# A change to a kernel

A Trainium2 kernel in raw Bass for eight cores. Each change is traced through the code before it is run; then its result is given, and at the end why.

## The inputs

From the reference program:

~~~python
D_MODEL = 1024
BATCH = 8
SEQ = 2048
DEPTH = 4
GRID_W = 64
HEAD_DIM = 64
N_Q_HEADS = 8
N_KV_HEADS = 2
Q_GROUP = N_Q_HEADS // N_KV_HEADS
ATTN_DIM = N_Q_HEADS * HEAD_DIM
KV_DIM = N_KV_HEADS * HEAD_DIM
Q_BLOCK = 128
ROPE_THETA = 10000.0
ROPE_AXIS_DIM = HEAD_DIM // 2
CONV_HEADS = 8
CONV_DIM = CONV_HEADS * HEAD_DIM
IN_DIM = ATTN_DIM + 2 * KV_DIM + 3 * CONV_DIM
MIX_DIM = ATTN_DIM + CONV_DIM
POOL_WINDOWS = (2, 4, 8, 16)
POOL_GROUP = D_MODEL // len(POOL_WINDOWS)
D_FF = 2816
N_EVEN = (DEPTH + 1) // 2
N_ODD = DEPTH // 2
RMS_EPS = 1e-6
kernel_name = "hybrid_attn_shortconv_pool_convffn_encoder"
def setup_inputs(seed: int = 0) -> dict:
    key = jax.random.key(seed)
    ks = jax.random.split(key, 12)
    f32 = jnp.float32
    x = jax.random.normal(ks[0], (BATCH, SEQ, D_MODEL), f32)
    norm_g = 1.0 + 0.05 * jax.random.normal(ks[1], (DEPTH, 4, D_MODEL), f32)
    mix_w_in = jax.random.normal(ks[2], (N_EVEN, D_MODEL, IN_DIM), f32) * D_MODEL ** -0.5
    q_norm_g = 1.0 + 0.05 * jax.random.normal(ks[3], (N_EVEN, HEAD_DIM), f32)
    k_norm_g = 1.0 + 0.05 * jax.random.normal(ks[4], (N_EVEN, HEAD_DIM), f32)
    sconv_w = jax.random.normal(ks[5], (N_EVEN, 3, CONV_DIM), f32) * 3 ** -0.5
    mix_w_out = jax.random.normal(ks[6], (N_EVEN, MIX_DIM, D_MODEL), f32) * MIX_DIM ** -0.5
    pool_w = jax.random.normal(ks[7], (N_ODD, len(POOL_WINDOWS), POOL_GROUP, POOL_GROUP), f32) * POOL_GROUP ** -0.5
    pool_scale = 1.0 + 0.1 * jax.random.normal(ks[8], (N_ODD, D_MODEL), f32)
    ffn_w_up = jax.random.normal(ks[9], (DEPTH, D_MODEL, 2 * D_FF), f32) * D_MODEL ** -0.5
    ffn_conv_w = jax.random.normal(ks[10], (DEPTH, 3, 2 * D_FF), f32) * 3 ** -0.5
    ffn_w_down = jax.random.normal(ks[11], (DEPTH, D_FF, D_MODEL), f32) * D_FF ** -0.5
    return {"x": x, "norm_g": norm_g, "mix_w_in": mix_w_in, "q_norm_g": q_norm_g,
            "k_norm_g": k_norm_g, "sconv_w": sconv_w, "mix_w_out": mix_w_out,
            "pool_w": pool_w, "pool_scale": pool_scale, "ffn_w_up": ffn_w_up,
            "ffn_conv_w": ffn_conv_w, "ffn_w_down": ffn_w_down}
~~~

## The kernel

This version passes the check below. Parts that the changes do not touch are left out, as marked.

~~~python
from contextlib import ExitStack
import math
import numpy as np
import concourse.bass as bass
import concourse.mybir as mybir
from concourse.bass_utils import run_bass_kernel_spmd
F32 = mybir.dt.float32
BF16 = mybir.dt.bfloat16
AF = mybir.ActivationFunctionType
ALU = mybir.AluOpType
S = 2048
D = 1024
NCH = 8
# ... lines 14 to 150 left out
class Sem:
    def __init__(self, name, book):
        self.name, self.book, self.handle, self.count = name, book, None, 0
    def event(self, n, keys):
        self.count += n
        for key in keys:
            had = self.book.at.get((self.name, key))
            if self.book.final:
                assert had == self.count, (self.name, key, had, self.count)
            else:
                assert had is None, (self.name, key)
            self.book.at[self.name, key] = self.count
class Engine:
    def __init__(self, e, book):
        self.e, self.book, self.got, self.pending, self.ins = e, book, {}, None, None
        self.now = 0
    def wait_ge(self, sem, key):
        value = self.book.value(sem, key)
        if value <= self.got.get(sem.name, 0):
            return
        self.got[sem.name] = value
        if self.e is None:
            return
        if self.pending:
            self.e.wait_ge(*self.pending)
        self.pending = (sem.handle, value)
# ... lines 177 to 182 left out
    def then_inc(self, sem, *keys, n=1):
        sem.event(n, keys)
        if sem.name == "pe_done":
            for key in keys:
                self.book.step[key] = self.now
        if self.e is not None:
            self.ins.then_inc(sem.handle, n)
    def mm(self, out, lhsT, rhs, start, stop):
        if self.e is not None:
            self.put(self.e.matmul(out, lhsT, rhs, start=start, stop=stop))
        return self
    def act(self, out, in_, func, bias=None, scale=1.0):
        if self.e is not None:
            kw = {} if bias is None else {"bias": bias}
            self.put(self.e.activation(out=out, in_=in_, func=func, scale=scale, **kw))
        return self
    def tt(self, out, in0, in1, op):
        if self.e is not None:
            self.put(self.e.tensor_tensor(out=out, in0=in0, in1=in1, op=op))
        return self
    def stt(self, out, in0, scalar, in1, op0, op1):
        if self.e is not None:
            self.put(self.e.scalar_tensor_tensor(out=out, in0=in0, scalar=scalar, in1=in1, op0=op0, op1=op1))
        return self
    def ts(self, out, in0, s1, op0, s2=None, op1=None):
        if self.e is not None:
            if op1 is None:
# ... lines 210 to 213 left out
    def copy(self, out, in_):
        if self.e is not None:
            self.put(self.e.tensor_copy(out=out, in_=in_))
        return self
    def memset(self, out, value):
        if self.e is not None:
            self.put(self.e.memset(out, value))
        return self
    def recip(self, out, in_):
        if self.e is not None:
            self.put(self.e.reciprocal(out=out, in_=in_))
        return self
    def absmax(self, out, in_):
        if self.e is not None:
            self.put(self.e.reduce_max(out=out, in_=in_, axis=mybir.AxisListType.X, apply_absolute_value=True))
        return self
    def swap16(self, out, in_):
        if self.e is not None:
# ... lines 232 to 234 left out
    def dma(self, out, in_):
        if self.e is not None:
            self.put(self.e.dma_start(out=out, in_=in_))
        return self
NW = 4
# ... lines 240 to 262 left out
    for n, (tt, j) in enumerate(queries):
# ... lines 264 to 288 left out
class Kernel:
    def __init__(self):
# ... lines 291 to 297 left out
        self.d_win = dt("w_in", [2, 9, 128, 2048], F32, kind="ExternalInput").ap()
# ... lines 299 to 319 left out
        self.w = [self.alloc(2048, BF16, "w") for _ in range(NW)]
# ... lines 321 to 362 left out
        self.book = Book()
        self.where, self.out_at, self.last, self.turn = {}, {}, {}, 0
# ... lines 365 to 388 left out
    def plan_weights(self):
        self.w_src, self.w_at = [], {}
        def item(key, src):
            self.w_at[key] = len(self.w_src)
            self.w_src.append(src)
        for li in range(DEPTH):
            if li % 2 == 0:
# ... lines 396 to 398 left out
                for one in FILLS:
                    w = self.fill_weights(li, one)
                    if w and w[0] not in self.w_at:
# ... lines 402 to 410 left out
            for r in range(3):
                for c in range(NFC):
                    item(("up", li, r, c), self.d_wup[li, c])
                for k in range(NFC // 2):
                    item(("dn", li, r, k), self.d_wdn[li, k])
    def fill_weights(self, li, one):
        if one[0] == "q":
            return ("q", li, one[1] * 2 + one[2] // 2), (one[2] % 2) * 1024
        if one[0] == "conv":
            n = 3 * one[2] + ("gate c", "conv in", "gate b").index(one[3])
            return ("c", li, one[1], 3 + n // 2), (n % 2) * 1024
        if one[0] == "out":
            return ("out", li, one[1], one[2] // 2), (one[2] % 2) * 1024
        return None
    def fill_ends(self, li):
        last = {}
        for n, one in enumerate(FILLS):
            w = self.fill_weights(li, one)
            if w:
                last[w[0]] = n
        return {n: self.w_used(key) for key, n in last.items()}
    def weight(self, key, lo, n):
        return self.w[self.w_at[key] % NW][:, lo:lo + n]
    def need_w(self, pe, key):
        n = self.w_at[key]
        pe.wait_ge(self.w_in[n % NW], ("w", n))
    def w_used(self, key):
        return ("w used", self.w_at[key])
    def build(self):
        nc, book = self.nc, self.book
        with ExitStack() as stack:
            self.pe_done = Sem("pe_done", book)
            self.act_done = Sem("act_done", book)
            self.dve_done = Sem("dve_done", book)
            self.pool_done = Sem("pool_done", book)
# ... lines 446 to 458 stand in the diff
                for s in sems:
                    s.count = 0
                for program in programs:
                    program(Engine(None, book))
            book.final = True
            for s in sems:
                s.count = 0
                s.handle = stack.enter_context(nc.semaphore(s.name))
            with nc.Block() as block:
                @block.tensor
                def _(e):
                    self.pe_program(Engine(e, book))
                @block.scalar
                def _(e):
                    self.act_program(Engine(e, book))
                @block.vector
                def _(e):
                    self.dve_program(Engine(e, book))
                @block.gpsimd
                def _(e):
                    self.pool_program(Engine(e, book))
                @block.sync
                def _(e):
                    self.sp_program(Engine(e, book))
# ... lines 483 to 489 stand in the diff
            if li % 2 == 0:
                if li:
                    self.pe_side.begin(self.pe_chain(pe, li - 1, 2))
                self.pe_attention(pe, li)
            for r in range(3):
                self.pe_window(pe, li, r)
        self.pe_side.begin(self.pe_chain(pe, DEPTH - 1, 2))
        self.pe_side.until(NEVER - 1)
    def act_program(self, act):
        self.act_side = Side()
        act.wait_ge(self.dve_done, "constants")
        for li in range(DEPTH):
            if li % 2 == 0:
                if li:
                    self.act_side.begin(self.act_chain(act, li - 1, 2))
                self.act_attention(act, li)
            if li == 0:
                act.wait_ge(self.prm_in[1], "prm")
            for r in range(3):
                self.act_window(act, li, r)
        self.act_side.begin(self.act_chain(act, DEPTH - 1, 2))
        self.act_side.until(NEVER - 1)
    def dve_program(self, dve):
        self.dve_side = Side()
        self.pair_user = [None, None]
        dve.memset(self.ones[:, :], 1.0).then_inc(self.dve_done, "c0")
        dve.memset(self.blk[:, :], 0.0).then_inc(self.dve_done, "c1")
        dve.wait_ge(self.dve_done, "c1")
        dve.memset(self.blk[0:64, 0:64], 1.0).then_inc(self.dve_done, "c2")
        dve.memset(self.blk[64:128, 64:128], 1.0).then_inc(self.dve_done, "c3")
        dve.memset(self.cst[:, 4:5], LOG_SCALE * math.log(2.0)).then_inc(self.dve_done, "c4")
        dve.memset(self.cst[:, 0:1], EPS).then_inc(self.dve_done, "constants")
        dve.wait_ge(self.prm_in[0], "prm")
        for li in range(DEPTH):
            if li % 2 == 0:
                if li:
                    self.dve_side.begin(self.dve_chain(dve, li - 1, 2))
                self.dve_attention(dve, li)
            for r in range(3):
                self.dve_window(dve, li, r)
        self.dve_side.begin(self.dve_chain(dve, DEPTH - 1, 2))
        self.dve_side.until(NEVER - 1)
    def pool_program(self, pool):
        self.pool_side = Side()
        self.w_next = 0
        for c in range(NCH):
            pool.memset(self.hT[:, c * self.HW + 14:c * self.HW + 16], 0.0)
            pool.memset(self.hT[:, c * self.HW + S + 16:c * self.HW + S + 18], 0.0)
        pool.then_inc(self.pool_done, "pads")
        for li in range(DEPTH):
            if li % 2 == 0:
                if li:
                    self.pool_side.begin(self.pool_chain(pool, li - 1, 2))
                self.pool_attention(pool, li)
            for r in range(3):
                self.pool_window(pool, li, r)
        self.pool_side.begin(self.pool_chain(pool, DEPTH - 1, 2))
        self.pool_side.until(NEVER - 1)
    def sp_program(self, sp):
        sp.dma(self.prm[:, 0:PL.early], self.d_prm[:, 0:PL.early]).then_inc(self.prm_in[0], "prm", n=16)
# ... lines 550 to 556 stand in the diff
        for li in range(0, DEPTH, 2):
            if li:
                self.sp_tables(sp, li, 0)
                self.sp_tables(sp, li, 1)
            for tt in range(4):
                self.sp_keys(sp, li, tt)
                self.sp_tables(sp, li, tt + 2)
            self.sp_tables(sp, li, 6)
            self.sp_tables(sp, li, 7)
        li = DEPTH - 1
        for r in range(3):
            t0, t1 = RANGES[1][r:r + 2]
            for d in range(NCH):
                self.x_ffn(sp, li, r, d)
                sp.dma(self.d_y[d][:, t0:t1], self.xt(d, t0, t1)).then_inc(self.y_out, ("y", r, d), n=16)
        sp.wait_ge(self.y_out, ("y", 2, NCH - 1))
        if sp.e is not None:
            sp.e.wait_ge(*sp.pending)
    def sp_tables(self, sp, li, use):
        t0 = TABLE_TILES[use] * 512
        if use >= 2:
            sp.wait_ge(self.dve_done, ("table used", li, use - 2))
        elif li:
            sp.wait_ge(self.pe_done, ("dn", li - 1, 2, 7))
        sp.dma(self.ct[use % 2][:, :], self.d_cos[:, t0:t0 + 512]).then_inc(self.cos_in[use % 2], ("cos", li, use), n=16)
        sp.dma(self.st[use % 2][:, :], self.d_sin[:, t0:t0 + 512]).then_inc(self.sin_in[use % 2], ("sin", li, use), n=16)
    def sp_keys(self, sp, li, tt):
        sp.wait_ge(self.dve_done, ("k", li, tt))
        t0, t1 = tt * 512, tt * 512 + 512
        for half in range(2):
# ... lines 587 to 592 stand in the diff
            if n >= NW:
                pool.wait_ge(self.pe_done, ("w used", n - NW))
            pool.dma(self.w[n % NW][:, :], self.w_src[n]).then_inc(self.w_in[n % NW], ("w", n), n=16)
            self.w_next += 1
    def acquire(self, pe, b):
        for sem, key in self.free[b]:
            pe.wait_ge(sem, key)
    def give(self, banks, sem, key):
        for b in banks:
            self.free[b] = ((sem, key),)
    def next_bank(self, pe):
        b = self.turn % 8
        self.turn += 1
        self.acquire(pe, b)
        return b
# ... lines 608 to 614 stand in the diff
        self.acquire(pe, 2 * s + 1)
        return s
    def pe_sum(self, pe, norm, n, sq):
        s = self.next_slot(pe)
        for p0, p1 in self.halves(n):
            for c in range(NCH):
# ... lines 621 to 627 stand in the diff
        act.act(out, sums, AF.Ln, bias=self.cst[:, 0:1], scale=scale).then_inc(self.act_done, ("ln", norm))
        act.wait_ge(self.act_done, ("ln", norm))
        act.act(out, out, AF.Exp, scale=-0.5).then_inc(self.act_done, ("root", norm))
    def act_root_wide(self, act, norm, n, out):
        self.act_root(act, norm, self.wide(self.where.get(norm, 0), n, 0, n), out[:, 0:n])
    def x_ffn(self, eng, li, r, d):
        if self.last_of(li, r) and d % 2 == 0:
            eng.wait_ge(self.dve_done, ("x ffn", li, r, d))
        else:
            eng.wait_ge(self.pool_done, ("x ffn", li, r, d))
    def last_of(self, li, r):
        return li % 2 == 1 and r == 2
    def x_mix(self, eng, li, part, d):
        if (li % 2 and d % 2 == 0) or (li % 2 == 0 and part < 2):
            eng.wait_ge(self.dve_done, ("x mix", li, part, d))
        else:
            eng.wait_ge(self.pool_done, ("x mix", li, part, d))
    def first_slot(self, li, r):
        return SPAN * (3 * li + r)
    def begin_chain(self, side, chain, tiles, li, r):
        if r:
            side.begin(chain(li, r - 1))
        elif li % 2:
            side.begin(chain(li - 1, 2))
        else:
            side.begin(tiles(li))
    def pe_window(self, pe, li, r):
        self.begin_chain(self.pe_side, lambda *k: self.pe_chain(pe, *k), lambda k: self.pe_tiles(pe, k), li, r)
        t0, t1 = RANGES[li % 2][r:r + 2]
        n, base = t1 - t0, self.first_slot(li, r)
        pe.wait_ge(self.dve_done, ("h", (li, 2, r if li % 2 else r + 1), NCH - 1))
        for c in range(NFC):
            w = ("up", li, r, c)
            self.need_w(pe, w)
            for half, what in ((0, "u"), (1, "g")):
# ... lines 663 to 671 left out
                self.where[what, li, r, c] = s
                self.give((2 * s, 2 * s + 1), self.dve_done, (what + " conv", li, r, c))
            self.pe_side.until(base + c)
        for d in range(NCH):
            s = self.next_slot(pe)
            for c in range(NFC):
# ... lines 678 to 680 left out
                pe.wait_ge(self.pool_done, ("act", li, r, c))
# ... lines 682 to 692 left out
            self.where["dn", li, r, d] = s
            self.give((2 * s, 2 * s + 1), self.act_done, ("ev", li, r, d))
            self.pe_side.until(base + NFC + d)
    def act_window(self, act, li, r):
# ... lines 697 to 699 left out
        for c in range(NFC + 1):
            if c < NFC:
                act.wait_ge(self.pe_done, ("u", li, r, c))
                if c >= 3:
                    act.wait_ge(self.pool_done, ("act", li, r, c - 3))
                else:
                    self.t_free(act, li, r, c)
                act.act(self.t[c % 3][:, 0:n], self.wide(self.where.get(("u", li, r, c), 0), n + 2, 1, n + 1), AF.Copy,
# ... lines 708 to 713 left out
            if c < NFC:
# ... lines 715 to 717 left out
                act.act(self.t[3 + c % 3][:, 0:n], self.wide(self.where.get(("g", li, r, c), 0), n + 2, 1, n + 1), AF.Copy,
# ... lines 719 to 721 left out
        for d in range(NCH):
# ... lines 723 to 725 left out
            act.act(self.ev[d][:, 0:n], self.wide(self.where.get(("dn", li, r, d), 0), n, 0, n), AF.Copy)
# ... lines 727 to 731 left out
    def t_free(self, act, li, r, k):
        if li % 2 == 0 and r == 0:
            return
        if r:
            act.wait_ge(self.pool_done, ("act", li, r - 1, NFC - 1))
        else:
            act.wait_ge(self.pool_done, ("act", li - 1, 2, NFC - 1))
# ... lines 739 to 751 left out
            return (li, 2, 3)
        k = (li, r - 1) if r else (li - 1, 2)
        if k[0] == DEPTH - 1:
            return (k[0], 3, k[1])
        return (k[0] + 1, 0, k[1])
    def dve_window(self, dve, li, r):
        self.begin_chain(self.dve_side, lambda *k: self.dve_chain(dve, *k), lambda k: self.dve_tiles(dve, k), li, r)
        t0, t1 = RANGES[li % 2][r:r + 2]
        n, base = t1 - t0, self.first_slot(li, r)
        for c in range(NFC):
            for half, what in ((0, "u"), (1, "g")):
                t = self.t[3 * half + c % 3][:, 0:n]
                s = self.where.get((what, li, r, c), 0)
                dve.wait_ge(self.act_done, (what + " mid", li, r, c))
                dve.stt(t, self.wide(s, n + 2, 0, n), self.pc(f"fcw{li}", half * NFC + c), t, ALU.mult, ALU.add)
                dve.then_inc(self.dve_done, (what + " left", li, r, c))
                dve.wait_ge(self.dve_done, (what + " left", li, r, c))
                dve.stt(t, self.wide(s, n + 2, 2, n + 2), self.pc(f"fcw{li}", 88 + half * NFC + c), t, ALU.mult, ALU.add)
                dve.then_inc(self.dve_done, (what + " conv", li, r, c))
            self.dve_side.until(base + c)
        self.dve_side.until(base + SPAN - 1)
    def pool_window(self, pool, li, r):
        self.begin_chain(self.pool_side, lambda *k: self.pool_chain(pool, *k), lambda k: self.pool_tiles(pool, k), li, r)
        t0, t1 = RANGES[li % 2][r:r + 2]
        n, base = t1 - t0, self.first_slot(li, r)
        if li % 2 == 0 and r == 1:
            pool.wait_ge(self.dve_done, ("x mix", li, 1, 7))
            pool.dma(self.wp[:, :], self.d_wpool[li // 2]).then_inc(self.wp_in, ("wp", li + 1), n=16)
        for c in range(NFC):
            pool.wait_ge(self.act_done, ("gelu", li, r, c))
            pool.wait_ge(self.dve_done, ("u conv", li, r, c))
# ... lines 783 to 789 stand in the diff
        self.pool_side.until(base + SPAN - 1)
    def chain_slots(self, li, r):
        k = 3 * li + r + 1
        return SPAN * k, RANGES[li % 2][r], RANGES[li % 2][r + 1]
    def pe_chain(self, pe, li, r):
        base, t0, t1 = self.chain_slots(li, r)
        nl, n = li + 1, t1 - t0
        yield base
        self.pe_sum(pe, (li, 3, r), n, self.sq)
        if nl == DEPTH:
            return
        yield base + 17
        self.pe_sum(pe, (nl, 0, r), AHEAD[r + 1] - AHEAD[r] if nl % 2 == 0 else n, self.sq)
        if nl % 2 == 0:
            return
        n = MIXED[r + 1] - MIXED[r]
        norm, s = (nl, 1, r), None
        for d in range(NCH):
            if d % 2 == 0:
                yield base + (22.5, 24, 25.5, 27)[d // 2]
            self.pe_map(pe, nl, r, d, 0)
            if d % 2:
                yield base + (23, 24.5, 26, 27.5)[d // 2]
                if s is None:
                    s = self.next_slot(pe)
                    self.held = s
                for c in (d - 1, d):
                    pe.wait_ge(self.act_done, ("sq", norm, c))
                    for p0, p1 in self.halves(n):
                        pe.mm(self.wide(s, n, p0, p1), self.ones[:, :], self.msq[c % 4][:, p0:p1], c == 0, c == NCH - 1)
                    if c < NCH - 1:
                        pe.then_inc(self.pe_done, ("part sum", norm, c))
        pe.then_inc(self.pe_done, ("sum", norm))
        self.where[norm], self.held = s, None
        self.give((2 * s, 2 * s + 1), self.act_done, ("ln", norm))
# ... lines 825 to 829 left out
    def pe_map(self, pe, li, r, d, again):
# ... lines 831 to 833 left out
        pe.wait_ge(self.wp_in, ("wp", li))
# ... lines 835 to 840 left out
        self.where["map", li, r, d, again] = s
# ... lines 842 to 845 left out
    def act_chain(self, act, li, r):
# ... lines 847 to 866 left out
        for d in range(NCH):
# ... lines 868 to 871 left out
            else:
                act.wait_ge(self.pool_done, ("act", *self.host(li, r), NFC - 1))
            s = self.where.get(("map", nl, r, d, 0), 0)
# ... lines 875 to 911 left out
    def dve_chain(self, dve, li, r):
# ... lines 913 to 944 left out
        for d in range(NCH):
            yield base + 28 + d * 0.1
            t = self.t[d % 6][:, 0:m1 - m0]
            s = self.where.get(("map", nl, r, d, 1), 0)
# ... lines 949 to 961 left out
    def dve_scale(self, dve, norm, c, t0, t1, root):
        dve.wait_ge(self.act_done, ("root", norm))
        dve.stt(self.ht(c, t0, t1), self.xt(c, t0, t1), self.pc(f"g{norm[0]}_{norm[1]}", c), root[:, 0:t1 - t0],
                ALU.mult, ALU.mult)
        dve.then_inc(self.dve_done, ("h", norm, c))
# ... lines 967 to 972 left out
    def dve_pooled(self, dve, li, r, c):
# ... lines 974 to 982 left out
        else:
            dve.wait_ge(self.pool_done, ("act", *self.host(li - 1, r), NFC - 3))
# ... lines 985 to 1008 left out
        if c == 2:
            dve.wait_ge(self.pool_done, ("act", *self.host(li - 1, r), NFC - 2))
# ... lines 1011 to 1033 left out
    def pool_chain(self, pool, li, r):
        base, t0, t1 = self.chain_slots(li, r)
        nl = li + 1
        for d in range(NCH):
            yield base + 2 + d
            if not (self.last_of(li, r) and d % 2 == 0):
                x = self.xt(d, t0, t1)
                pool.wait_ge(self.dve_done, ("ffn scaled", li, r, d))
                pool.tt(x, x, self.ev[d][:, 0:t1 - t0], ALU.add).then_inc(self.pool_done, ("x ffn", li, r, d))
# ... lines 1043 to 1045 left out
        for d in range(1, NCH, 2):
# ... lines 1047 to 1049 left out
            pool.tt(x, x, self.t[d % 6][:, 0:m1 - m0], ALU.add).then_inc(self.pool_done, ("x mix", nl, r, d))
# ... lines 1051 to 1060 left out
    def need_h(self, eng, li, tt):
        if li:
            eng.wait_ge(self.dve_done, ("h", (li, 0, 1 if tt < 2 else 2), NCH - 1))
        else:
            eng.wait_ge(self.dve_done, ("h", (0, 0, tt), NCH - 1))
    def pe_attention(self, pe, li):
        self.turn = self.ring % 4 * 2
# ... lines 1068 to 1070 left out
        for tt in range(EARLY[li]):
            self.pe_key(pe, li, tt, self.next_bank(pe))
            if li and tt == 0:
                self.pe_side.until(base)
                self.turn = self.ring % 4 * 2
# ... lines 1076 to 1085 left out
        if li:
            self.ring = (self.turn + 1) // 2
# ... lines 1088 to 1090 left out
        side.begin(self.pe_tile_sums(pe, li))
        credit, cost = 0.0, 0.0
        for i in range(0, len(STEPS) + LAG, 2):
            pe.now = i + 1
            if i == LATE_STEP:
                late = range(EARLY[li], 4)
                for tt in late:
                    self.acquire(pe, 6)
                    self.pe_key(pe, li, tt, 6)
                    self.acquire(pe, 7)
                    self.pe_value(pe, li, tt, 7)
                for tt in late:
                    b = 6 + tt % 2
                    self.acquire(pe, b)
                    self.pe_key_sum(pe, li, tt, b)
            if i < len(STEPS):
                self.pe_scores(pe, li, i)
                self.pe_scores(pe, li, i + 1)
                if i >= LATE_STEP:
                    credit = min(credit, 2) + 2 * RATE[li]
            while credit > 0 and cost is not None:
                cost = next(fill, NEVER)
                credit -= cost or 0
            if cost is None:
                cost = 0.0
            side.until(i + 1)
            if i >= LAG:
                self.pe_values(pe, li, i - LAG)
                self.pe_values(pe, li, i - LAG + 1)
        for _ in fill:
            pass
# ... lines 1122 to 1128 stand in the diff
            self.need_w(pe, w)
            self.acquire(pe, d % 4)
            for _ in self.mixed(pe, li, self.bank(d % 4), w, d, 3):
                pass
            self.pe_out_done(pe, li, 3, d, w)
            self.where["out", li, 3, d] = d % 4
            self.give((d % 4,), self.act_done, ("out ev", li, 3, d))
            if d == 3:
                self.acquire(pe, 4)
                for k in range(NCH):
                    pe.wait_ge(self.act_done, ("sq", (li, 1, 2), k))
                    pe.mm(self.bank(4), self.ones[:, :], self.osq[2][k][:, :], k == 0, k == NCH - 1)
                pe.then_inc(self.pe_done, ("sum", (li, 1, 2)))
                self.where[li, 1, 2] = 4
                self.give((4,), self.act_done, ("ln", (li, 1, 2)))
    def pe_tile_sum(self, pe, tt):
        b = self.next_bank(pe)
        for c in range(NCH):
            pe.wait_ge(self.act_done, ("sq", (0, 0, tt), c))
            pe.mm(self.bank(b), self.ones[:, :], self.hsq[tt % 2][c][:, :], c == 0, c == NCH - 1)
        pe.then_inc(self.pe_done, ("sum", (0, 0, tt)))
        self.where[0, 0, tt] = b
        self.give((b,), self.act_done, ("ln", (0, 0, tt)))
    def pe_key(self, pe, li, tt, b):
        w = ("kv", li)
        self.need_w(pe, w)
        self.need_h(pe, li, tt)
        for _ in self.project(pe, self.bank(b), w, 0, tt * 512):
            pass
        pe.then_inc(self.pe_done, ("k", li, tt))
        self.where["k", li, tt] = b
        self.give((b,), self.act_done, ("k mul", li, tt))
    def pe_value(self, pe, li, tt, b):
# ... lines 1162 to 1171 left out
        self.where["v", li, tt] = b
        self.give((b,), self.act_done, ("v", li, tt))
    def pe_key_sum(self, pe, li, tt, b):
# ... lines 1175 to 1177 left out
        self.where["k sum", li, tt] = b
        self.give((b,), self.act_done, ("ln", ("k", li, tt)))
    def pe_first_query(self, pe, li, b):
# ... lines 1181 to 1185 left out
        self.where["q", li, 0, 0] = b
        self.give((b,), self.act_done, ("q mul", li, 0, 0))
    def pe_query_sum(self, pe, li, tt, j, b):
# ... lines 1189 to 1191 left out
        self.where["q sum", li, tt, j] = b
        self.give((b,), self.act_done, ("ln", ("q", li, tt, j)))
    def pe_scores(self, pe, li, i):
# ... lines 1195 to 1198 left out
        pe.wait_ge(self.k_twice[kc // 4], ("k twice", li, kc // 4, 1))
# ... lines 1200 to 1223 left out
    def pe_fill(self, pe, li):
# ... lines 1225 to 1237 left out
        for n, one in enumerate(FILLS):
# ... lines 1239 to 1266 left out
            self.where[key] = b
# ... lines 1268 to 1286 left out
    def pe_tile_sums(self, pe, li):
        due = 0
        for tt, which in ((0, 1), (0, 2), (1, 1), (1, 2)):
# ... lines 1290 to 1295 left out
            norm = (li, which, tt)
            b = 6 if self.last[6] <= self.last[7] else 7
            self.acquire(pe, b)
            for d in range(NCH):
                pe.wait_ge(self.pool_done, ("sq", norm, d))
                pe.mm(self.bank(b), self.ones[:, :], self.osq[tt][d][:, :], d == 0, d == NCH - 1)
            pe.then_inc(self.pe_done, ("sum", norm))
            self.where[norm] = b
            self.give((b,), self.act_done, ("ln", norm))
# ... lines 1305 to 1313 left out
    def act_attention(self, act, li):
        base = self.first_slot(li, 0)
        if li == 0:
            act.wait_ge(self.prm_in[0], "prm")
            self.act_tile_squares(act, 0)
            self.act_tile_root(act, 0)
        for tt in range(EARLY[li]):
# ... lines 1321 to 1352 left out
                act.wait_ge(self.pe_done, ("scores", li, i))
                if i >= 4:
                    act.wait_ge(self.pe_done, ("values", li, i - 4))
                elif i == 0:
                    act.wait_ge(self.dve_done, ("bound", li))
                b = (i % 2) * 2
                act.act(self.pt[i % 4][:, :], self.ps[:, b * 512:b * 512 + 1024], AF.Exp, bias=self.cst[:, 1:2], scale=0.125)
                act.then_inc(self.act_done, ("exp", li, i))
            soft.until(i)
            fill.until(i)
            side.until(i)
        soft.until(NEVER - 1)
        fill.until(NEVER - 1)
        side.until(NEVER - 1)
        for d in range(NCH):
            act.wait_ge(self.pe_done, ("out", li, 3, d))
            act.act(self.oev[3][d][:, :], self.bank(self.where.get(("out", li, 3, d), 0)), AF.Copy)
            act.then_inc(self.act_done, ("out ev", li, 3, d))
    def act_softmax(self, act, li):
        for i in range(15, len(STEPS), 16):
            j, qt, _ = STEPS[i]
            yield i + LAG
            act.wait_ge(self.pe_done, ("values", li, i))
            if i > 15:
                act.wait_ge(self.dve_done, ("att", li, *((qt, j - 1) if j else (qt - 1, 3))))
            else:
                act.wait_ge(self.dve_done, ("k", li, 3))
            act.act(self.den[:, :], self.bank(5), AF.Ln, scale=2.0 ** LOG_SCALE).then_inc(self.act_done, ("ln den", li, i))
            yield i + LAG + 2
            act.wait_ge(self.act_done, ("ln den", li, i))
            act.act(self.den[:, :], self.den[:, :], AF.Exp, bias=self.cst[:, 4:5], scale=-1.0)
# ... lines 1384 to 1390 stand in the diff
            act.then_inc(self.act_done, ("sq", (0, 0, tt), c))
    def act_tile_root(self, act, tt):
        if tt > 1:
            act.wait_ge(self.dve_done, ("h", (0, 0, tt - 2), 7))
        self.act_root(act, (0, 0, tt), self.bank(self.where.get((0, 0, tt), 0)), self.root[tt % 2][:, 0:512])
    def act_key(self, act, li, tt):
        n = self.rope_at("k", tt)
        act.wait_ge(self.pe_done, ("k", li, tt))
        if n >= 2:
            act.wait_ge(self.pe_done, ("sum", self.rope_key(li, n - 2)))
        act.act(self.qsq[n % 2][:, :], self.bank(self.where.get(("k", li, tt), 0)), AF.Square)
        act.then_inc(self.act_done, ("k sq", li, tt))
        self.act_scaled(act, ("k", li, tt))
    def act_value(self, act, li, tt):
        act.wait_ge(self.pe_done, ("v", li, tt))
        act.act(self.vT[:, tt * 512:tt * 512 + 512], self.bank(self.where.get(("v", li, tt), 0)), AF.Copy)
        act.then_inc(self.act_done, ("v", li, tt))
    def act_scaled(self, act, key):
        kind, li = key[0], key[1]
        n = self.rope_at(kind, *key[2:])
        if n >= 2:
            act.wait_ge(self.dve_done, self.rope_key(li, n - 2))
        act.act(self.pair(n)[0][:, :], self.bank(self.where.get(key, 0)), AF.Copy, scale=self.pc(f"g{kind}{li // 2}"))
        act.then_inc(self.act_done, (kind + " mul", *key[1:]))
    def act_first_query_square(self, act, li):
        act.wait_ge(self.pe_done, ("q", li, 0, 0))
        act.act(self.qsq[1][:, :], self.bank(self.where.get(("q", li, 0, 0), 0)), AF.Square)
        act.then_inc(self.act_done, ("q sq", li, 0, 0))
    def rope_root(self, key):
        n = self.rope_at(key[0], *key[2:])
        return (self.num, self.den)[n % 2] if n < 5 else self.root[1]
    def act_rope_root(self, act, key, bank):
        li, n = key[1], self.rope_at(key[0], *key[2:])
# ... lines 1424 to 1426 left out
        self.act_root(act, key, self.bank(self.where.get((bank, *key[1:]), 0)), self.rope_root(key)[:, 0:512], 1.0 / 64)
    def act_fill(self, act, li):
        for kind, *which in FILLS:
            key = ("q", li, *which)
            if kind == "q":
# ... lines 1432 to 1435 left out
                act.act(self.qsq[n % 2][:, :], self.bank(self.where.get(key, 6)), AF.Square)
# ... lines 1437 to 1448 left out
            act.act(out, self.bank(self.where.get(("q sum", li, *which), 6)), AF.Ln, bias=self.cst[:, 0:1], scale=1.0 / 64)
# ... lines 1450 to 1453 left out
    def act_tile_roots(self, act, li):
        for tt in range(2):
            for which in (1, 2):
                norm = (li, which, tt)
                yield self.book.due(("sum", norm)) - 1
# ... lines 1459 to 1466 left out
                self.act_root(act, norm, self.bank(self.where.get(norm, 6)), self.root[0][:, 0:512])
# ... lines 1468 to 1472 left out
    def act_tiles(self, act, li):
# ... lines 1474 to 1476 left out
        self.act_root(act, (li, 1, 2), self.bank(self.where.get((li, 1, 2), 0)), self.root[0][:, 0:512])
# ... lines 1478 to 1500 left out
    def dve_attention(self, dve, li):
# ... lines 1502 to 1515 left out
            self.dve_side.until(base + 18)
        for tt in range(EARLY[li]):
            if tt or li == 0:
                self.dve_rope_first(dve, li, ("k", li, tt), tt, self.rope_at("k", tt))
            self.dve_rope_last(dve, li, ("k", li, tt), self.rope_at("k", tt))
            if tt == 0:
                self.dve_rope_first(dve, li, ("q", li, 0, 0), 0, 1)
                self.dve_rope_last(dve, li, ("q", li, 0, 0), 1)
                if li == 0:
                    self.dve_tile_norm(dve, 1)
            if li == 0 and tt < 2:
                self.dve_tile_norm(dve, tt + 2)
        if li:
            self.dve_side.until(base + SPAN - 1)
        for tt in range(EARLY[li], 4):
            self.dve_rope_first(dve, li, ("k", li, tt), tt, self.rope_at("k", tt))
        for tt in range(EARLY[li], 4):
            self.dve_rope_last(dve, li, ("k", li, tt), self.rope_at("k", tt))
        if li == 0:
            dve.wait_ge(self.prm_in[1], "prm")
        soft, fill, side = Side(), Side(), Side()
        soft.begin(self.dve_softmax(dve, li))
        fill.begin(self.dve_fill(dve, li))
        fill.begin(self.dve_queries(dve, li))
        side.begin(self.dve_tile_norms(dve, li))
        for i in range(len(STEPS) + LAG):
            soft.until(i)
            fill.until(i)
            side.until(i)
        soft.until(NEVER - 1)
        fill.until(NEVER - 1)
# ... lines 1547 to 1553 stand in the diff
    def pair_free(self, dve, u):
        if self.pair_user[u % 2]:
            dve.wait_ge(self.dve_done, self.pair_user[u % 2])
    def dve_rope_first(self, dve, li, key, use, u):
        n = self.rope_at(key[0], *key[2:])
        t1, t2 = self.turned if u is None else self.pair(u)
        if n < 5:
            dve.wait_ge(self.act_done, (key[0] + " mul", *key[1:]))
        else:
            dve.wait_ge(self.act_done, (key[0] + " sq", *key[1:]))
            dve.wait_ge(self.dve_done, self.rope_key(li, n - 1))
            dve.ts(t1[:, :], self.bank(self.where.get(key, 0)), self.pc(f"gq{li // 2}"), ALU.mult)
            dve.then_inc(self.dve_done, (key[0] + " mul", *key[1:]))
            dve.wait_ge(self.dve_done, (key[0] + " mul", *key[1:]))
        dve.swap16(t2[:, :], t1[:, :]).then_inc(self.dve_done, (key[0] + " swap", *key[1:]))
        dve.wait_ge(self.dve_done, (key[0] + " swap", *key[1:]))
        dve.wait_ge(self.cos_in[use % 2], ("cos", li, use))
        dve.tt(t1[:, :], t1[:, :], self.ct[use % 2][:, :], ALU.mult).then_inc(self.dve_done, (key[0] + " cos", *key[1:]))
        dve.wait_ge(self.sin_in[use % 2], ("sin", li, use))
        dve.tt(t2[:, :], t2[:, :], self.st[use % 2][:, :], ALU.mult)
        if key == ("q", li, 0, 0) or (key[3] == 3 if key[0] == "q" else key[2] > 0):
            dve.then_inc(self.dve_done, (key[0] + " sin", *key[1:]), ("table used", li, use))
        else:
            dve.then_inc(self.dve_done, (key[0] + " sin", *key[1:]))
        dve.wait_ge(self.dve_done, (key[0] + " sin", *key[1:]))
        dve.tt(t1[:, :], t1[:, :], t2[:, :], ALU.add).then_inc(self.dve_done, (key[0] + " rot", *key[1:]))
    def dve_rope_last(self, dve, li, key, u):
        t1, root, tt = (self.turned if u is None else self.pair(u))[0], self.rope_root(key), key[2]
        dve.wait_ge(self.act_done, ("root", key))
        dve.wait_ge(self.dve_done, (key[0] + " rot", *key[1:]))
        if key[0] == "q":
# ... lines 1585 to 1592 left out
        if u is not None:
# ... lines 1594 to 1607 left out
    def dve_fill(self, dve, li):
        e, u = li // 2, 1
        so = PL.off[f"scw{e}"]
        def conv(half):
            nonlocal u
            for c in range(4):
                for k, (t0, t1) in enumerate(CONV_COLS[half]):
# ... lines 1615 to 1618 left out
                    dve.copy(g, self.bank(self.where.get(("gate c", li, half, c, k), 6), 0, t1 - t0))
# ... lines 1620 to 1634 left out
                    dve.tt(self.z[:, z0:z0 + t1 - t0], self.bank(self.where.get(("conv in", li, half, c, k), 6), 0, t1 - t0),
# ... lines 1636 to 1644 left out
                for k in range(2):
# ... lines 1646 to 1663 left out
                    dve.tt(self.convT[:, o:o + 512], self.bank(self.where.get(("gate b", li, half, c, k), 6)), t[:, :], ALU.mult)
# ... lines 1665 to 1667 left out
        def out(tt):
            for d in range(NCH):
# ... lines 1670 to 1673 left out
                dve.copy(self.oev[tt][d][:, :], self.bank(self.where.get(("out", li, tt, d), 6)))
# ... lines 1675 to 1689 left out
    def dve_out_scaled(self, dve, li, tt, d, root):
        ev = self.oev[tt][d][:, :]
        dve.wait_ge(self.act_done, ("root", (li, 1, tt)))
        dve.stt(ev, ev, self.pc(f"g{li}_1", d), root[:, 0:512], ALU.mult, ALU.mult)
        dve.then_inc(self.dve_done, ("out scaled", li, tt, d))
    def dve_tile_norms(self, dve, li):
        for tt in range(2):
            for d in range(NCH):
                yield self.book.due(("sum", (li, 1, tt))) + 2 + d
                self.dve_out_scaled(dve, li, tt, d, self.root[0])
                x = self.xt(d, tt * 512, tt * 512 + 512)
                dve.wait_ge(self.dve_done, ("out scaled", li, tt, d))
                dve.tt(x, x, self.oev[tt][d][:, :], ALU.add).then_inc(self.dve_done, ("x mix", li, tt, d))
            for c in range(NCH):
                yield self.book.due(("sum", (li, 2, tt))) + 2 + c
                self.dve_scale(dve, (li, 2, tt), c, tt * 512, tt * 512 + 512, self.root[0])
    def dve_tiles(self, dve, li):
        base = self.first_slot(li, 0)
        for d in range(NCH):
            yield base + 2 + d // 2
            self.dve_out_scaled(dve, li, 2, d, self.root[0])
        for d in range(NCH):
            yield base + 10 + d
            self.dve_out_scaled(dve, li, 3, d, self.root[1])
        for tt, root in ((2, 0), (3, 1)):
            for c in range(NCH):
                yield base + 22
                self.dve_scale(dve, (li, 2, tt), c, tt * 512, tt * 512 + 512, self.root[root])
    def pool_attention(self, pool, li):
        base = self.first_slot(li, 0)
# ... lines 1720 to 1726 stand in the diff
        items.begin(self.pool_items(pool, li))
        side.begin(self.pool_tile_squares(pool, li))
        for i in range(len(STEPS)):
            items.until(i)
            side.until(i)
        items.until(NEVER - 1)
        side.until(NEVER - 1)
    def pool_items(self, pool, li):
        for n in range(self.w_at["kv", li], self.w_at["out", li, 3, 3] + 1):
            yield self.book.due(self.w_used_key(n)) - 1
            self.pool_weights(pool, n + NW + 1)
    def w_used_key(self, n):
        return ("w used", n)
    def pool_tile_squares(self, pool, li):
        for tt in range(2):
            for d in range(NCH):
                yield self.book.due(("out", li, tt, 7)) + d // 2
                pool.wait_ge(self.pe_done, ("out", li, tt, 7))
                pool.wait_ge(self.dve_done, ("out ev", li, tt, d))
                pool.wait_ge(self.dve_done, ("q", li, 3, 3))
                o = self.oev[tt][d][:, :]
                pool.tt(self.osq[tt][d][:, :], o, o, ALU.mult).then_inc(self.pool_done, ("sq", (li, 1, tt), d))
            for d in range(NCH):
                yield self.book.due(("sum", (li, 1, tt))) + 3 + d
                self.x_mix(pool, li, tt, d)
                pool.wait_ge(self.pe_done, ("sum", (li, 1, tt)))
                x = self.xt(d, tt * 512, tt * 512 + 512)
                pool.tt(self.osq[tt][d][:, :], x, x, ALU.mult).then_inc(self.pool_done, ("sq", (li, 2, tt), d))
    def pool_tiles(self, pool, li):
        base = self.first_slot(li, 0)
        for tt, slot in ((2, 3), (3, 10)):
            for d in range(NCH):
# ... lines 1759 to 1761 left out
                pool.tt(x, x, self.oev[tt][d][:, :], ALU.add).then_inc(self.pool_done, ("x mix", li, tt, d))
# ... lines 1763 to 1767 left out
def prep_shared(norm_g, mix_w_in, q_norm_g, k_norm_g, sconv_w, mix_w_out, pool_w, pool_scale,
                ffn_w_up, ffn_conv_w, ffn_w_down):
    cosT, sinT = rope_tables()
    return {
# ... lines 1772 to 1774 left out
        "w_in": np.stack([pairs(pack_w_in(mix_w_in[e])) for e in range(2)]),
# ... lines 1776 to 1791 left out
~~~

## The check

Each version is built for the chip and then run in the instruction-level simulator with its race detector on. The run must end, and the outputs must be finite and agree with the reference within bounds. A version can fail by a data race, a semaphore race, a deadlock, NaN or inf, wrong values, a read of memory that it has not written, or a refusal by the build. The simulator fills memory that was never written with NaN and refuses most reads of bytes that still belong to an earlier tile. The race detector takes semaphore waits and drains, with what follows from them, as order. Queue order serves between TensorE's matmuls and transposes, except in the row-tile case below; on another engine it does not order a compute instruction's write after an earlier compute instruction's read, whatever the distance. It also counts as data races, when nothing orders them, two engines on one PSUM bank and 32-partition quadrant, reads included; two matmuls from different row tiles of one tiling mode into one bank and quadrant; and two Pool instructions in which different Q7 cores both read or both write the same 16 partitions, the cores being counted from each operand's start partition. A wait on an engine's compute instruction covers its earlier compute instructions. Most reads of SBUF or PSUM bytes last written under another tensor's name are refused, padding included.

## Change 1, to the kernel above

~~~diff
--- before.py
+++ after.py
@@ -446,13 +446,14 @@
             self.w_in = [Sem(f"w_in{k}", book) for k in range(NW)]
             self.wp_in = Sem("wp_in", book)
             self.x_in = [Sem(f"x_in{k}", book) for k in range(4)]
+            self.x_first = [Sem(f"x_first{k}", book) for k in range(NCH)]
             self.prm_in = [Sem(f"prm_in{k}", book) for k in range(2)]
             self.cos_in = [Sem(f"cos_in{k}", book) for k in range(2)]
             self.sin_in = [Sem(f"sin_in{k}", book) for k in range(2)]
             self.k_twice = [Sem(f"k_twice{k}", book) for k in range(4)]
             self.y_out = Sem("y_out", book)
             sems = [self.pe_done, self.act_done, self.dve_done, self.pool_done, *self.w_in, self.wp_in, *self.x_in,
-                    *self.prm_in, *self.cos_in, *self.sin_in, *self.k_twice, self.y_out]
+                    *self.x_first, *self.prm_in, *self.cos_in, *self.sin_in, *self.k_twice, self.y_out]
             programs = (self.pe_program, self.act_program, self.dve_program, self.pool_program, self.sp_program)
             for _ in range(2):
                 book.at.clear()
@@ -483,7 +484,7 @@
     def pe_program(self, pe):
         self.pe_side = Side()
         self.free = {b: () for b in range(8)}
-        self.ring, self.held = 0, None
+        self.ring, self.held, self.rest = 0, None, None
         pe.wait_ge(self.dve_done, "constants")
         pe.wait_ge(self.pool_done, "pads")
         for li in range(DEPTH):
@@ -550,7 +551,7 @@
         for tt in range(4):
             for c in range(NCH):
                 sp.dma(self.xt(c, tt * 512, tt * 512 + 512), self.d_x[c][:, tt * 512:tt * 512 + 512])
-                sp.then_inc(self.x_in[tt], ("x in", tt, c), n=16)
+                sp.then_inc(self.x_in[tt] if tt else self.x_first[c], ("x in", tt, c), n=16)
             if tt < 2:
                 self.sp_tables(sp, 0, tt)
         sp.dma(self.prm[:, PL.early:PL.n], self.d_prm[:, PL.early:PL.n]).then_inc(self.prm_in[1], "prm", n=16)
@@ -587,6 +588,11 @@
             p0, q0 = half * 64, 64 - half * 64
             sp.dma(self.kT[p0:p0 + 64, S + t0:S + t1], self.kT[q0:q0 + 64, t0:t1])
             sp.then_inc(self.k_twice[tt], ("k twice", li, tt, half), n=16)
+    def x_arrived(self, eng, tt, c):
+        if tt == 0:
+            eng.wait_ge(self.x_first[c], ("x in", 0, c))
+        else:
+            eng.wait_ge(self.x_in[tt], ("x in", tt, NCH - 1))
     def pool_weights(self, pool, upto):
         while self.w_next < min(upto, len(self.w_src)):
             n = self.w_next
@@ -608,7 +614,9 @@
     def next_slot(self, pe):
         s = self.ring % 4
         self.ring += 1
-        if s == self.held:
+        if s == self.held or (s == self.rest and self.held is None):
+            if s == self.rest:
+                self.rest = None
             s = self.ring % 4
             self.ring += 1
         self.acquire(pe, 2 * s)
@@ -621,7 +629,7 @@
                 pe.wait_ge(self.act_done, ("sq", norm, c))
                 pe.mm(self.wide(s, n, p0, p1), self.ones[:, :], sq[c][:, p0:p1], c == 0, c == NCH - 1)
         pe.then_inc(self.pe_done, ("sum", norm))
-        self.where[norm] = s
+        self.where[norm] = self.rest = s
         self.give((2 * s, 2 * s + 1), self.act_done, ("ln", norm))
     def act_root(self, act, norm, sums, out, scale=1.0 / D):
         act.wait_ge(self.pe_done, ("sum", norm))
@@ -783,7 +791,7 @@
             pool.tt(self.actb[:, c * 687:c * 687 + n], self.t[3 + c % 3][:, 0:n], self.t[c % 3][:, 0:n], ALU.mult)
             pool.then_inc(self.pool_done, ("act", li, r, c))
             self.pool_side.until(base + c)
-            self.pool_weights(pool, self.w_at["up", li, r, c] + NW + 1)
+            self.pool_weights(pool, self.w_at["up", li, r, c] + NW + 2)
         for k in range(NFC // 2):
             self.pool_side.until(base + NFC - 1.01 + 16 * (k + 1) / 22)
             self.pool_weights(pool, self.w_at["dn", li, r, k] + NW + 1)
@@ -1122,7 +1130,7 @@
         side.until(NEVER - 1)
         self.pe_last_out(pe, li)
         pe.now = 0
-        self.ring = 0
+        self.ring, self.rest = 0, None
     def pe_last_out(self, pe, li):
         for d in range(NCH):
             w = ("out", li, 3, d // 2)
@@ -1384,7 +1392,7 @@
             act.then_inc(self.act_done, ("over den", li, i))
     def act_tile_squares(self, act, tt):
         for c in range(NCH):
-            act.wait_ge(self.x_in[tt], ("x in", tt, NCH - 1))
+            self.x_arrived(act, tt, c)
             if tt > 1:
                 act.wait_ge(self.pe_done, ("sum", (0, 0, tt - 2)))
             act.act(self.hsq[tt % 2][c][:, :], self.xt(c, tt * 512, tt * 512 + 512), AF.Square)
@@ -1547,7 +1555,7 @@
         side.until(NEVER - 1)
     def dve_tile_norm(self, dve, tt):
         for c in range(NCH):
-            dve.wait_ge(self.x_in[tt], ("x in", tt, NCH - 1))
+            self.x_arrived(dve, tt, c)
             self.dve_scale(dve, (0, 0, tt), c, tt * 512, tt * 512 + 512, self.root[tt % 2])
     def pair(self, u):
         return self.rope[2 * (u % 2)], self.rope[2 * (u % 2) + 1]
@@ -1720,7 +1728,8 @@
         if li:
             self.pool_side.until(base + SPAN - 1)
         else:
-            pool.wait_ge(self.x_in[0], ("x in", 0, NCH - 1))
+            for c in range(NCH):
+                self.x_arrived(pool, 0, c)
             self.pool_weights(pool, 3)
             pool.wait_ge(self.x_in[1], ("x in", 1, NCH - 1))
         items, side = Side(), Side()
~~~

### Trace

1. Hunks, in order.
- Eight semaphores `x_first0..7` are created and listed in `sems`.
- `pe_program` starts `self.rest = None`.
- `sp_program`: tile-0 loads increment `x_first[c]`, other tiles still `x_in[tt]`.
- New helper `x_arrived(eng, tt, c)`.
- `next_slot` may skip slot `rest` once, when nothing is held (PSUM banks 2s, 2s+1).
- `pe_sum` records `self.rest = s`.
- `pool_window`: the prefetch bound in the up loop goes from `NW + 1` to `NW + 2` (weight buffers `w[0..3]`).
- The end of `pe_attention` resets `rest`.
- `act_tile_squares`, `dve_tile_norm` and `pool_attention` use `x_arrived`.

2. Semaphore creation. The printed list gives 4 engine, 4 `w_in`, 1 `wp_in`, 4 `x_in`, 8 `x_first`, 2+2+2 for parameters and tables, 4 `k_twice` and 1 `y_out`: 32. The Trainium skill gives 256 per core, so there is room. All eight are in `sems`, so each gets a handle and a count reset.

3. Do key and count agree for `x_first`? SP does `then_inc(self.x_first[c], ("x in", 0, c), n=16)` once per c, so the recorded value is 16. `x_arrived` waits `self.x_first[c], ("x in", 0, c)`: same semaphore, same key, value 16. One DMA per semaphore means 16 cannot be filled by another transfer, which is the partial-count trap the skill's DMA page describes. For tt = 1, 2, 3 the wait remains `("x in", tt, 7)`, value 128, the sum of all eight DMAs.

4. Can anything still wait on `x_in[0]`, which is now never incremented? All three printed waits that could name it are changed. `pool.wait_ge(self.x_in[1], ...)` remains and is incremented by tt = 1. Some x consumers lie in lines left out; no printed line waits on `x_in[0]`.

5. Are tile-0 bytes read before they land? ACT: at c = 0 it waits `x_first[0]`, then squares `xt(0, 0, 512)`; at c = 4 it waits `x_first[4]`; at c = 7 `x_first[7]`. Each read touches only chunk c. DVE waits per c before `dve_scale` on the same chunk. Pool waits on all eight; `wait_ge` emits an older pending wait when a new one comes, so seven waits go out and the eighth stays pending for the next instruction or wait. Later in-place x updates on DVE come after its own eight waits. No early read appears.

6. `next_slot` by hand. Take `ring = 5`, `held` None, and a sum placed in slot 1: `rest = 1`, ring 6. The next calls give 2, 3, 0. At ring 9, s = 1 equals `rest`, so `rest` becomes None and s = 2, ring 11. The following calls are 3, 0, 1. In every case both banks pass through `acquire`, so a bank is rewritten only after its `free` event. The skipped slot keeps its `("ln", norm)` entry and is acquired on the next visit.

7. Held and rest together. If s equals `held`, the next slot is taken, possibly `rest`, and acquired through its ln event. If `held == rest`, the first branch clears `rest` and still skips. With `held` None only one skip can occur, so a held slot cannot be returned. The held accumulating banks are therefore not handed out.

8. Is the plan repeated identically in the dry passes and the final build? `pe_program` resets `ring`, `held` and `rest`, and the PE program alone moves them. Readers fetch slots from `self.where`, so the changed numbering reaches ACT and DVE. `pe_attention` turns `ring` into `turn`, and its printed bank uses go through `next_bank` or `acquire`. The opening bank handling of `pe_scores` is left out.

9. Can the skip deadlock PE? After it, g(c+1) may reuse the slot of u(c), needing `("u conv", li, r, c)`. That needs u mid c on ACT, which waits on PE u(c) and pool act c-3, both earlier work. None needs g(c+1). The held phase already runs on three slots.

10. Prefetch bound, first trip. With c = 0 after attention, `pool_items` ended with loads below out33 + 5, which is up0 + 4. The bound up0 + 6 issues up4 and up5, waiting for used(up0) and used(up1). So Pool now waits for PE's up(c+1). Is that a cycle? Pool has just finished act 0, which waited on `u conv` 0 and `gelu` 0, so the convs that free up1's slots are done. Weight up1 was already loaded. Before up1, PE runs `pe_side.until(base)`, where `pe_sum` waits on ACT squares of the evacuated output; Pool's own chain item starts at `base + 2`, after it.

11. Middle trip, c = 17: Pool waits for used(up18). PE first runs side items up to base + 17, including the `(nl, 0, r)` sum. Those squares need x ffn, whose Pool items lie at base + 2 to base + 9, long finished. ACT's u mid 18 would need act 15, also finished. For even layers, Pool x-mix items start at slots 3 and 10; `pe_tiles` and the exact yields are left out, so that dependency cannot be run to the end.

12. Last trip, c = 21: the bound reaches dn4, waiting for used(dn0). Suspicion: Pool now waits inside the up loop for the down phase. An item of 2048 columns holds 16 blocks, consistent with `16 * (k + 1) / 22`; dn0 is therefore used within d = 0, blocks c = 0..15. PE waits there on act 0..15, while Pool has issued act through 21 with its increment attached. The d = 0 slots need convs or an ln, none behind this Pool point. PE maps start at base + 22.5, after d = 0, so they do not precede used(dn0). No cycle. The k = 0 call then adds nothing, since its bound dn0 + 5 is already reached.

13. Buffer overwrite: load n still waits `("w used", n - NW)` before writing `w[n % NW]`, and the PE read of n - 4 precedes that event. Each `w_in` gains its next 16 only after PE consumed the previous value. The larger bound changes timing only; `min(upto, len(self.w_src))` caps the end.

14. Weighing: no fault follows from the printed lines. The riskiest access is Pool's blocking wait for up(c+1) or dn0, closed by `pool.wait_ge(self.dve_done, ("u conv", li, r, c))` with the gelu wait before it, and by PE needing only act 0..15 for dn0. Residual doubt is a hidden PE side item needing a slightly later Pool item, a hang. The forecast is a pass.

Verdict before the run: it passes the check (chance of passing: 83 in 100).

### Result

The version passed the check.

## Why change 1 passed

A near version deadlocked:

~~~text
DeadlockException: Deadlock detected!
simulate(): machine quiescent with 61 timeline(s) still parked — deadlock:
  core 0 I-12565: parked on SemWait { wait: SyncWait { sync_type: semaphore, id: 101, ant_name: Some("act_done"), wait_mode: sem_ge_imm, wait_value: Some(1461), wait_reg: None }, receive_overhead_ns: 29 }
  core 0 I-12
~~~

From that version to this one:

~~~diff
--- before.py
+++ after.py
@@ -453,6 +453,6 @@
             self.k_twice = [Sem(f"k_twice{k}", book) for k in range(4)]
             self.y_out = Sem("y_out", book)
-            sems = [self.pe_done, self.act_done, self.dve_done, self.pool_done, *self.w_in, self.wp_in, *self.x_in, *self.x_first,
-                    *self.prm_in, *self.cos_in, *self.sin_in, *self.k_twice, self.y_out]
+            sems = [self.pe_done, self.act_done, self.dve_done, self.pool_done, *self.w_in, self.wp_in, *self.x_in,
+                    *self.x_first, *self.prm_in, *self.cos_in, *self.sin_in, *self.k_twice, self.y_out]
             programs = (self.pe_program, self.act_program, self.dve_program, self.pool_program, self.sp_program)
             for _ in range(2):
@@ -1131,5 +1131,5 @@
         self.pe_last_out(pe, li)
         pe.now = 0
-        self.ring = 0
+        self.ring, self.rest = 0, None
     def pe_last_out(self, pe, li):
         for d in range(NCH):
~~~

The fragile place is the slot rotation. `pe_sum` stores `self.where[norm] = self.rest = s`, and `next_slot` then passes over that slot once if nothing is held. The skip falls when the rotation next comes back to that slot. Before `pe_attention` of layer 2, `pe_program` begins `pe_chain(pe, li - 1, 2)`, whose `pe_sum` sets `rest`, and `pe_attention` ends by restarting the rotation at slot 0. `self.ring, self.rest = 0, None` drops the old mark there.

The near version had `self.ring = 0`. A mark not yet consumed would survive and make the first window of layer 2 skip a slot within its first four `next_slot` tries, shifting the rotation. That run stopped with 61 parked timelines, one waiting for `act_done` at 1461. The only other differing lines rewrap the `sems` list, so the reset is what prevented the stop.

The exact cycle is not printed. One candidate, inferred from printed lines: `pe_last_out` leaves bank 4, in slot 2, to be freed by ACT's `("ln", (li, 1, 2))`, so skipping slot 0 or 1 puts `g` of chunk 0 there, and PE waits for ACT while ACT may still be waiting for that `g`; where `act_tiles` runs this ln is left out. With the reset, `acquire` still guards both banks. The rule comes from the code and the message: changing slot order must leave waits acyclic.

On a chip. No chip run of this version is shown, and a pass in the simulator leaves that open.

The trace in hindsight. The forecast was right. Steps 10 to 12 decided it by following Pool's deeper prefetch.

Step 10 is false in "where `pe_sum` waits on ACT squares of the evacuated output; Pool's own chain item starts at `base + 2`": the trip after attention is r = 0 of an even layer, where `begin_chain` runs `pe_tiles` and `pool_tiles`, so no chain is there. It is also false in "so the convs that free up1's slots are done": after the restart at slot 0, up0 takes slots 0 and 1, and slot 2, the next in the rotation, was last used in attention, where bank 4 is freed by `("ln", (li, 1, 2))`, not by a conv.

Step 6 traced the skip but nowhere is the reset after attention traced, the line the near run turned on. Step 11 left the even layers open over left-out lines; the pass settles that doubt, and step 14's doubt about a hidden hang, for this schedule in the simulator.

To carry over. When a slot allocator gains a remembered mark, check that every place that restarts its rotation also clears the mark, and follow the shifted slot waits together with any prefetch wait deepened in the same change.
